# A change to a kernel

A Trainium2 kernel in Tile. Each change is traced through the code before it is run; then its result is given, and at the end why.

## The inputs

From the reference program:

~~~python
D_MODEL = 1024
BATCH = 1
SEQ = 256
DEPTH = 2
N_A_LAYERS = DEPTH // 2
N_B_LAYERS = DEPTH - N_A_LAYERS
EPS = 1e-6
PLE_DIM = 256
D_FF = ((8 * D_MODEL // 3 + 255) // 256) * 256
A_KEY_DIM = 128
A_HEADS = D_MODEL // A_KEY_DIM
A_VAL_DIM = D_MODEL // A_HEADS
A_WIDTH = A_HEADS * A_KEY_DIM
A_CHUNK = 64
B_HEADS = 16
B_NOPE = 128
B_ROPE = 64
B_VDIM = 128
B_Q_LORA = 512
B_KV_LORA = 256
Q_BLOCK = 128
ROPE_THETA = 10000.0
HEAD_DIM = 64
MOBA_HEADS = D_MODEL // (2 * HEAD_DIM)
NSA_HEADS = D_MODEL // (2 * HEAD_DIM)
NSA_KV_GROUPS = 2
NSA_HPG = NSA_HEADS // NSA_KV_GROUPS
MOBA_BLOCK = 256
MOBA_TOPK = 3
CMP_LEN = 32
CMP_STRIDE = 16
SLC_BLOCK = 64
SLC_TOPN = 16
WINDOW = 512
Q_CHUNK = 128
RMS_EPS = 1e-6
NEG = -1e9
FORCE_BONUS = 1e4
MOBA_W = MOBA_HEADS * HEAD_DIM
NSA_W = NSA_HEADS * HEAD_DIM
KV_W = NSA_KV_GROUPS * HEAD_DIM
SPLITS = [MOBA_W] * 4 + [NSA_W] + [KV_W] * 6 + [3 * NSA_HEADS] + [NSA_W]
D_IN = sum(SPLITS)
_drawn_inputs = setup_inputs
def setup_inputs(seed=0):
    out = dict(first_inputs(seed))
    for name, value in second_inputs(seed + 1).items():
        if name != "x":
            out[name + "_2"] = value
    return out
def setup_inputs(seed=0):
    import zlib
    import numpy as np
    out = dict(_drawn_inputs(seed))
    spreads = {}
    factors = {'a_out_gain': 4.461,
     'kv_norm_in': 8.0,
     'kv_latent_norm': 8.0,
     'b_q_norm': 8.0,
     'b_ada_2': 2.849,
     'pe_k_2': 8.0}
    for name, (base, spread) in spreads.items():
        noise = np.random.default_rng([zlib.crc32(name.encode()), seed]).standard_normal(out[name].shape)
        drawn = base * np.exp(spread * noise) if base else spread * noise
        out[name] = __import__('jax').numpy.asarray(drawn.astype(out[name].dtype))
    for name, factor in factors.items():
        out[name] = (out[name] * factor).astype(out[name].dtype)
    return out
~~~

## The kernel

This version passes the check below. Parts that the changes do not touch are left out, as marked.

~~~python
import math
from contextlib import ExitStack, contextmanager
import numpy as np
import concourse.bass as bass
import concourse.tile as tile
from concourse import bass_isa
from concourse import mybir
from concourse._compat import with_exitstack
F32 = mybir.dt.float32
F32R = mybir.dt.float32r
BF = mybir.dt.bfloat16
I32 = mybir.dt.int32
AF = mybir.ActivationFunctionType
OP = mybir.AluOpType
AX = mybir.AxisListType
D = 1024
FF = 2816
EPS = 1e-6
BIG = 2.0 ** 100
NEGM = -1e30
# ... lines 21 to 27 stand in the diff
    1036831949, 1033475085, 1030116802, 1026341397, 1023510243, 1019364175, 1016180025, 1012562930,
    1008981770, 1005959600, 1001931932, 998911607, 995049016, 991652109, 988353832, 984533390,
    981668463, 977573004, 974350870, 970790693, 967166816, 964208661, 960132947, 957076594]
C_DIST, C_DISTC, C_OKC, C_INVF, C_SGN, C_ID, C_MASK, C_COLS = (
    0, 384, 414, 416, 417, 418, 546, 1314)
def constants():
    c = np.zeros((128, C_COLS), np.float32)
    p = np.arange(128)
    c[:, C_ID:C_ID + 128] = np.eye(128)
    s, t = p[:, None], p[None, :]
    for i, m in enumerate((1, 2, 4, 8, 16)):
        c[:, C_MASK + 128 * i:C_MASK + 128 * (i + 1)] = (
            (s // (2 * m) == t // (2 * m)) & (s % (2 * m) < m) & (t % (2 * m) >= m))
    c[:, C_MASK + 640:C_MASK + 768] = s == t
    for m in (32, 64):
        c[:, C_MASK + 512:C_MASK + 640] += (
            (s // (2 * m) == t // (2 * m)) & (s % (2 * m) < m) & (t % (2 * m) >= m))
    q, k = p[:, None], p[None, :]
    c[:, C_DIST:C_DIST + 128] = c[:, C_DIST + 256:C_DIST + 384] = np.where(q >= k, q - k, BIG)
    c[:, C_DIST + 128:C_DIST + 256] = q + 128 - k
# ... lines 48 to 55 left out
class Step:
    __slots__ = ("load", "tok", "joint", "first", "grp")
    def __init__(self, load, tok, joint, first, grp):
        self.load, self.tok, self.joint, self.first, self.grp = load, tok, joint, first, grp
class Builder:
    def __init__(self, ctx, tc, a, stop=None):
        self.tc, self.nc, self.a, self.stop = tc, tc.nc, a, stop
        pool = lambda n, b, **k: ctx.enter_context(tc.tile_pool(name=n, bufs=b, **k))
        self.const = pool("const", 1)
        self.rawp = pool("raw", 3)
        self.whip = pool("whi", 7)
        self.wlop = pool("wlo", 7)
        self.t4p = pool("t4", 15)
        self.t2p = pool("t2", 5)
        self.h32p = pool("h32", 2)
        self.junkp = pool("junk", 1)
        self.t1p = pool("t1", 3)
        self.pp = pool("P", 4)
        self.ptp = pool("PT", 2)
        self.biasp = pool("bias", 2)
        self.smallp = pool("small", 12)
        self.miscp = pool("misc", 1)
# ... lines 78 to 84 stand in the diff
        return self.t4p.tile([128, 1024], dt, name=name, tag="t4")
    def t4v(self, k, dt=F32, name="t4"):
        return self.t4(dt, name).rearrange("p (k n) -> p k n", k=k)
    def t4hl(self, name):
        return [self.t4v(4, F32R, name) for _ in range(2)]
    def t2(self, dt=F32, name="t2"):
        return self.t2p.tile([128, 512], dt, name=name, tag="t2")
    def t1(self, dt=F32, name="t1"):
        return self.t1p.tile([128, 256], dt, name=name, tag="t1")
    def prob(self):
        return self.pp.tile([128, 416], F32, name="P", tag="P")
    def small(self, n, name="sm"):
        return self.smallp.tile([128, 16], F32, name=name, tag="sm")[:, :n]
    def acc(self):
        return self.accp.tile([128, 512], F32, name="acc", tag="acc")
    def att(self):
        return self.attp.tile([128, 512], F32, name="att", tag="att")
    def tr(self):
        return self.attp.tile([128, 512], F32, name="tr", tag="att")
    def unit(self, parts, nk, n, order=None, spare=False, pool=False):
        nc = self.nc
        raw = self.rawp.tile([128, 2048], F32, name="raw", tag="raw")[:, :nk * n].rearrange("p (k n) -> p k n", k=nk)
        for view, ap in parts:
            nc.sync.dma_start(out=view(raw), in_=ap)
        if self.then:
            self.then()
            self.then = None
        per = max(1, 1024 // n)
        out = []
        for k in range(0, nk, per):
            m = min(per, nk - k)
            hl = [p.tile([128, 1024], F32R, name=g, tag=g)[:, :m * n].rearrange("p (k n) -> p k n", k=m)
                  for p, g in (((self.t4p, "t4"),) * 2 if spare else ((self.whip, "whi"), (self.wlop, "wlo")))]
            for src, dst in order or [(lambda r: r,) * 2]:
                x = src(raw[:, k:k + m])
                nc.scalar.copy(out=dst(hl[0]), in_=x)
                (nc.gpsimd if pool else nc.vector).tensor_tensor(out=dst(hl[1]), in0=x, in1=dst(hl[0]), op=OP.subtract)
            out += [[x[:, i] for x in hl] for i in range(m)]
        return out
    def kunit(self, w, k0, nk, c0, n, **how):
        ap = w[k0 * 128:(k0 + nk) * 128, c0:c0 + n].rearrange("(k p) n -> p k n", p=128)
        return self.unit([(lambda r: r, ap)], nk, n, **how)
    @staticmethod
    def cols(w, s):
        return [x[:, s] for x in w]
    def mm3(self, out, l, r, first, last):
        self.poll()
        self.clock += 3 * (r[0].free_size() + 32)
        for i, (x, y) in enumerate(((0, 0), (0, 1), (1, 0))):
            self.nc.tensor.matmul(out, lhsT=l[x], rhs=r[y], start=first and i == 0, stop=last and i == 2)
    def mm(self, out, l, r, start=True, stop=True):
        self.clock += 4 * r.free_size() * max(l.shape[0], 64) * max(l.free_size(), 64) // 128 ** 2
        self.nc.tensor.matmul(out, lhsT=l, rhs=r, start=start, stop=stop)
    def add(self, load=None, tok=None, joint=None, first=None):
        self.steps.append(Step(load, tok, joint, first, self.grp))
    @contextmanager
    def group(self, on=True):
        self.ngrp += 1
        keep, self.grp = self.grp, self.ngrp if on else self.grp
        yield
        self.grp = keep
    def later(self, fn, age=1):
        self.dq.append([age, fn])
# ... lines 148 to 153 stand in the diff
        keep, self.inside = self.inside, True
        job[2]()
        self.inside = keep
    def poll(self):
        while not self.inside and self.jobs and min(j[0] for j in self.jobs) <= self.clock:
            self.run_job()
    def until(self, done):
        while not done():
            self.run_job()
    def event(self):
        due = [d for d in self.dq if d[0] <= 0]
        self.dq = [[d[0] - 1, d[1]] for d in self.dq if d[0] > 0]
        for _, fn in due:
            fn()
    def weave(self, main, extra):
        keep, self.steps = self.steps, []
        main()
        ms, self.steps = self.steps, []
        extra()
        es, n = self.steps, len(ms) - 4
        self.steps = keep
        k = 0
        for i, m in enumerate(ms):
            self.steps.append(m)
            while k < len(es) and (k + 1) * n <= (i + 1) * len(es) + n // 2:
                self.steps.append(es[k])
                k += 1
    def flush(self):
        st, W, wait = self.steps, {}, []
        n = len(st)
        def load(j):
            if j < n:
                W[j] = st[j].load() if st[j].load else None
# ... lines 187 to 201 left out
        for j in range(AHEAD):
            load(j)
        for i in range(n):
            g = st[i].grp
# ... lines 206 to 209 left out
            load(i + AHEAD)
            wait.append(i)
            last = g is not None and (i + 1 == n or st[i + 1].grp != g)
            while wait and (last or len(wait) > LAG) and (last or g is None or st[wait[0]].grp != g):
# ... lines 214 to 220 left out
        self.until(lambda: not self.jobs)
# ... lines 222 to 266 left out
    def after(self, t, g, nxt):
# ... lines 268 to 274 left out
        if nxt == "final":
            if t == 0 and g == 0:
                self.fn = self.t4(name="fn")
                nc.scalar.dma_start(out=self.fn, in_=self.a["final_norm"][None, :].to_broadcast([128, D]))
            nc.vector.tensor_tensor(out=X[:, s], in0=X[:, s], in1=self.fn[:, s], op=OP.mult)
# ... lines 280 to 295 left out
        if nxt != "plain":
            xs = self.src[t] = self.t4(name="xs")
# ... lines 298 to 343 left out
    def ffn(self, l, j, nxt, r=None):
# ... lines 345 to 347 left out
        S = {} if r is None else r
# ... lines 349 to 359 left out
        for c in range(6):
            n = 512 if c < 5 else 256
            nk = 1024 // n
            for k0 in range(0, 8, nk):
                def load(c=c, k0=k0, n=n, nk=nk):
                    parts = []
                    for g in range(2):
                        ap = w1[k0 * 128:(k0 + nk) * 128, g * FF + c * 512:g * FF + c * 512 + n]
                        parts.append((lambda r, g=g: r.rearrange("p k (g n) -> p k g n", g=2)[:, :, g],
                                      ap.rearrange("(k p) n -> p k n", p=128)))
                    return self.unit(parts, nk, 2 * n)
                def tok(t, w, c=c, k0=k0, n=n, nk=nk):
                    if k0 == 0:
                        ps = [self.acc() for _ in range(2 * n // 512)]
                        S["ps", t] = ps, [ps[0][:, :n], ps[-1][:, -n:]]
                    banks, gu = S["ps", t]
                    for k in range(nk):
                        for g, ps in enumerate(banks):
                            self.mm3(ps, self.tsl(self.hT, k0 + k, t), self.cols(w[k], slice(g * 512, (g + 1) * 512)),
                                     k0 + k == 0, k0 + k == 7)
                    if k0 + nk == 8:
# ... lines 381 to 386 left out
                with self.group(c == 0 and k0 < 2 * nk):
                    self.add(load, tok, first=first if c == 0 and k0 == 0 and r is None else None)
        self.out_proj(22, lambda kp: self.kunit(w2, kp * 2, 2, 0, D), aT, self.residual(0.5, nxt))
    def residual(self, f, nxt="plain"):
        def fin(t, ps):
# ... lines 392 to 400 left out
        return fin
    def out_proj(self, nk, load, aT, fin, last=2):
        S = {}
        for kp in range(nk // 2):
            def tok(t, w, kp=kp):
                if kp == 0:
                    S[t] = [self.acc() for _ in range(2)]
                end = kp == nk // 2 - 1
                for g, k in ((0, 0), (0, 1), (1, 0), (1, 1)) if end else ((0, 0), (1, 0), (0, 1), (1, 1)):
                    self.mm3(S[t][g], aT(kp * 2 + k, t), self.cols(w[k], slice(g * 512, (g + 1) * 512)),
                                 kp == 0 and k == 0, end and k == 1)
                if end:
                    with self.tc.high_priority(offset=60):
                        fin(t, S[t])
            if kp == nk // 2 - last:
                self.ngrp += 1
            keep, self.grp = self.grp, self.ngrp if kp >= nk // 2 - last else self.grp
            self.add(lambda kp=kp: load(kp), tok)
            self.grp = keep
    def act_gemm(self, w, c0, n, fin, first=None, K=8, h=None, **how):
        S = {}
        h = h or (lambda k, t: self.tsl(self.hT, k, t))
        per = min(K, 2048 // n)
        k0 = 0
        while k0 < K:
            nk = min(per, K - k0)
            def tok(t, wt, k0=k0, nk=nk):
                if k0 == 0:
                    S[t] = self.acc()
                for k in range(nk):
                    self.mm3(S[t][:, :n], h(k0 + k, t), wt[k],
                             k0 + k == 0, k0 + k == K - 1)
                if k0 + nk == K:
                    with self.tc.high_priority(offset=60):
                        fin(t, S[t])
            self.add(lambda k0=k0, nk=nk: self.kunit(w, k0, nk, c0, n, **how), tok,
                     first=first if k0 == 0 else None)
            k0 += nk
    def ple(self, l, nxt):
        nc, a = self.nc, self.a
        S = {}
        gains = self.gcol("norm_gains", l * 32 + 24, 8)
        def load_in():
            S["p"] = self.t4(name="pt")[:, :512].rearrange("p (t n) -> p t n", t=2)
            nc.scalar.dma_start(out=S["p"], in_=a["p"][l, 0].rearrange("(t p) n -> p t n", p=128))
            S["pT"] = self.t4v(4, F32R, "pT")
            return self.kunit(a["ple_w_in"][l], 0, 2, 0, D)
# ... lines 448 to 456 left out
        def tok_in(t, w):
            S["in", t] = self.t4(name="pin")
            ps = [self.acc() for _ in range(2)]
            for g in range(2):
                s = slice(g * 512, (g + 1) * 512)
                for k in range(2):
                    self.mm3(ps[g], [x[:, k] for x in S["pT", t]], self.cols(w[k], s), k == 0, k == 1)
                nc.scalar.copy(out=S["in", t][:, s], in_=ps[g])
        def fin(g):
# ... lines 466 to 475 left out
        self.add(load_in, tok_in, first=first_in)
        with self.group():
            self.act_gemm(a["ple_w_gate"][l], 0, 512, fin(0), first=first)
            self.act_gemm(a["ple_w_gate"][l], 512, 512, fin(1), spare=True)
# ... lines 480 to 493 left out
    def hgrn(self):
        nc, a = self.nc, self.a
        w = a["a_w_in"][0]
        S = {"v": {}, "sg": {}, "fqk": {}, "og": {}}
        gains = self.gcol("norm_gains", 8, 8)
        def load_masks(_):
            mt = self.t4(name="masks")[:, :768]
# ... lines 501 to 514 left out
        def feat(hg, h2, kind):
            def joint(wt):
                if kind == "f" and h2 == 0:
                    S["fqk"][hg] = [self.t4v(4, name=n) for n in ("F", "q", "k")]
                fqk = S["fqk"][hg]
                ps = self.acc()
                for i in range(2):
                    for k in range(8):
                        self.mm3(ps[:, i * 256:(i + 1) * 256], self.cols(wt[k], slice(i * 128, (i + 1) * 128)),
                                 [x[:, k] for x in self.hT], k == 0, k == 7)
                psv = ps.rearrange("p (h n) -> p h n", h=2)
                hs = slice(2 * h2, 2 * h2 + 2)
                if kind == "q":
                    nc.scalar.activation(out=fqk[1][:, hs], in_=psv, func=AF.Copy, scale=128.0 ** -0.5)
                    return
                nc.scalar.activation(out=fqk[0][:, hs], in_=psv, func=AF.Sigmoid)
                nc.scalar.activation(out=fqk[2][:, hs], in_=psv, func=AF.Sigmoid, scale=-1.0)
                lb = self.lb
                for i in range(2):
                    h = hg * 4 + 2 * h2 + i
                    nc.vector.tensor_scalar(out=fqk[0][:, 2 * h2 + i], in0=fqk[0][:, 2 * h2 + i],
                                            scalar1=lb[:, 8 + h:9 + h], scalar2=lb[:, h:h + 1],
                                            op0=OP.mult, op1=OP.add)
                    nc.vector.tensor_scalar(out=fqk[2][:, 2 * h2 + i], in0=fqk[2][:, 2 * h2 + i],
                                            scalar1=lb[:, 8 + h:9 + h], scalar2=None, op0=OP.mult)
            return joint
        def chain(hg):
            fqk = S["fqk"][hg]
            F, A, B = (x.rearrange("p h n -> p (h n)") for x in fqk)
            accs = [self.t2(name="sT") for _ in range(2)]
# ... lines 545 to 633 left out
        for hg in range(2):
            for kind, c0 in (("f", 1024), ("q", 0)):
                for h2 in range(2):
                    self.add(lambda c=c0 + hg * 512 + h2 * 256: self.kunit(w, 0, 8, c, 256), None, feat(hg, h2, kind))
            self.add(None, None, lambda _, hg=hg: chain(hg))
            if hg == 0:
                self.add(None, None, lambda _: outs(0))
        self.act_gemm(w, 2560, 512, fin_v(1))
        self.act_gemm(w, 3584, 512, fin_g(1))
        self.add(None, None, lambda _: outs(1))
        self.out_proj(8, lambda kp: self.kunit(a["a_w_out"][0], kp * 2, 2, 0, D),
                      lambda k, t: self.tsl(S["og"][k // 4], k % 4, t), self.residual(1.0))
    def rope_tables(self):
# ... lines 647 to 656 left out
        for name, turn in (("cosT", 0.25), ("sinT", 0.0)):
# ... lines 658 to 669 left out
            tabs.append(r)
# ... lines 671 to 681 left out
    def shared_kv(self):
        nc, a, const = self.nc, self.a, self.const
        S = {}
# ... lines 685 to 693 left out
        def fin(t, ps):
# ... lines 695 to 708 left out
        with self.group():
            self.act_gemm(a["kv_w_down"], 0, 320, fin, first=first, h=lambda k, t: self.tsl(kvT[k // 4 * 4], k % 4, t))
# ... lines 711 to 729 left out
    def pT_of(self, P):
        nc = self.nc
        self.clock += 3 * 256
# ... lines 733 to 738 left out
    def mla(self):
        nc, a = self.nc, self.a
        S = {}
        gains = self.gcol("norm_gains", 32 + 8, 8)
        cqT = [x[:, 0:4] for x in self.hT]
        def make_mask(_):
            cmask = S["mask"] = self.t4(name="cmask")[:, :384]
# ... lines 746 to 756 left out
        def kv_up(g):
            def tok(t, w):
                if t == 0:
                    S["V", g] = self.t4(name="V").rearrange("p (t n) -> p t n", t=2)
# ... lines 761 to 765 left out
            def joint(w):
                KT = S["K", g] = self.t4(name="KT").rearrange("p (h n) -> p h n", h=4)
                for h2 in range(2):
                    ps = self.acc()
                    for i in range(2):
                        for k in range(2):
                            c = (2 * h2 + i) * 256
                            self.mm3(ps[:, i * 256:(i + 1) * 256], self.cols(w[k], slice(c, c + 128)),
                                     [x[:, k] for x in self.ckvT], k == 0, k == 1)
                    nc.vector.tensor_copy(out=KT[:, 2 * h2:2 * h2 + 2], in_=ps.rearrange("p (h n) -> p h n", h=2))
            return tok, joint
        def load_q(c0):
# ... lines 778 to 780 left out
            ap = a["b_w_uq"][0][:, c0:c0 + 384].rearrange("(k p) n -> p k n", p=128)
            return self.unit([(lambda r: r, ap)], 4, 384, order)
        def q_up(g, h2):
            def joint(w):
                qT = self.t2(name="qT").rearrange("p (h n) -> p h n", h=2)
                ps = self.acc()
                for i in range(2):
                    for k in range(4):
                        self.mm3(ps[:, i * 256:(i + 1) * 256], self.cols(w[k], slice(i * 128, i * 128 + 128)),
# ... lines 790 to 792 left out
                for k in range(4):
                    self.mm3(pr, self.cols(w[k], slice(256, 384)), [x[:, k] for x in cqT], k == 0, k == 3)
                qr = self.t1(name="qr")
                self.rope(pr, scale, qr)
                self.at(READY, lambda: attend(g, h2, qT, qr))
            return joint
        def attend(g, h2, qT, qr):
            KT, V = S["K", g], S["V", g]
            ps = [self.att()[:, :384] for _ in range(2)]
            rows = [slice(i * 64, (i + 1) * 64) for i in range(2)]
            for t, o, nk in ((0, 0, 128), (1, 128, 256)):
                s = slice(t * 128, (t + 1) * 128)
                for i in range(2):
                    self.mm(ps[i][:, o:o + nk], qT[:, i, s], KT[:, 2 * h2 + i, :nk], True, False)
# ... lines 807 to 811 left out
            def turn():
                PT.extend(self.pT_of(p) for p in P)
                self.at(TURNED, out)
            def out():
                po = self.att().rearrange("p (h n) -> p h n", h=2)
                for i in range(2):
                    vs = slice((2 * h2 + i) * 128, (2 * h2 + i + 1) * 128)
                    self.mm(po[:, i], V[:, 0, vs], PT[i][:, 0:256], True, False)
                    self.mm(po[:, i, 128:], V[:, 1, vs], PT[i][:, 256:384], False, True)
                if h2 == 0:
                    S["o", g] = self.t4hl("oT")
                self.split(po, [x[:, 2 * h2:2 * h2 + 2] for x in S["o", g]])
                S["done", g * 2 + h2] = True
            self.at(SOFT, turn)
        def up(g):
            tok, joint = kv_up(g)
            self.add(lambda: self.kunit(a["kv_w_up"], 0, 2, g * 1024, 1024), tok, joint)
# ... lines 829 to 833 left out
        for g in range(4):
            if g > 1:
                up(g)
            for h2 in range(2):
                self.add(lambda g=g, h2=h2: load_q(g * 768 + h2 * 384), None, q_up(g, h2))
# ... lines 839 to 841 left out
        self.out_proj(16, lambda kp: self.kunit(a["b_w_out"][0], kp * 2, 2, 0, D), oT, self.residual(1.0))
# ... lines 843 to 846 left out
    def ada(self, l):
        nc, a = self.nc, self.a
        S = {}
        w = a["w_ada_2"][l]
        def load(c, kp):
            if c == 0 and kp == 0:
                S["acc"] = {}
            if kp == 0:
                S["acc"][c] = self.t4(name="ada")
# ... lines 856 to 869 left out
        def total(c):
            tot = self.t4(name="tot")
            nc.gpsimd.partition_all_reduce(tot, S["acc"][c], 128, bass_isa.ReduceOp.add)
            if c == 2:
                GP = self.t4(name="GP")
# ... lines 875 to 886 left out
        for c in range(3):
            for kp in range(4):
                self.add(lambda c=c, kp=kp: load(c, kp), None, joint(c, kp))
            self.add(None, None, lambda _, c=c: total(c))
    def bias(self, slope):
        b = self.biasp.tile([128, 416], F32, name="bias", tag="bias")[:, :414]
        self.nc.gpsimd.tensor_scalar(out=b, in0=self.C[:, C_DIST:C_DIST + 414], scalar1=-(2.0 ** -(slope + 1)),
                                     scalar2=1.0, op0=OP.mult, op1=OP.mult)
        return b
    def scores(self, ps, q, k, more=0):
        for t, o, nk in ((0, 0, 128 + more), (1, 128 + more, 256 + more)):
            for p, x, y in zip(ps, q, k):
                self.mm(p[:, o:o + nk], x[:, t * 128:(t + 1) * 128], y[:, :nk])
    def layer2(self, l):
        nc, a = self.nc, self.a
        w, w_out = a["w_in_2"][l], a["w_out_2"][l]
        S = {}
        fm = {}
        def first(t):
            G, sh, _ = self.mod[l]
            self.norm(t, G, sh)
        def fin_vm(t, ps):
            if t == 0:
                S["vm"] = self.t4(name="vm").rearrange("p (t n) -> p t n", t=2)
            nc.vector.tensor_copy(out=S["vm"][:, t], in_=ps)
# ... lines 912 to 917 stand in the diff
                    S["vv", t] = self.acc()
                for k in range(nk):
                    self.mm3(S["vv", t][:, :304].rearrange("p (b n) -> p b n", b=2), self.tsl(self.hT, k0 + k, t),
                             [bass.AP(tensor=x.tensor, offset=x[:, 128:].offset, ap=[list(x.ap[0]), [256, 2], [1, 152]])
                              for x in wt[k]], k0 + k == 0, k0 + k == 7)
                if k0 == 6:
                    vv = S["v", t] = self.t2(name="vsw")
                    nc.vector.tensor_copy(out=vv[:, :304], in_=S["vv", t][:, :304])
                    gt = S["gt", t] = self.miscp.tile([128, 24], F32, name="gates", tag=f"gates{t}")
                    nc.scalar.activation(out=gt, in_=S["vv", t][:, 280:304], func=AF.Sigmoid)
            def joint(wt, k0=k0, nk=nk):
                if k0 == 0:
                    S["kk"] = [self.att() for _ in range(2)]
                for k in range(nk):
                    for i in range(2):
# ... lines 933 to 945 stand in the diff
                for k in range(8):
                    self.mm3(ps[:, i * 256:(i + 1) * 256], self.cols(wt[k], slice(i * 128, (i + 1) * 128)),
                             [x[:, k] for x in self.hT], k == 0, k == 7)
            return ps.rearrange("p (h n) -> p h n", h=2)
        def pair_unit(c0):
            parts, order = [], []
            for g in range(2):
                parts.append((lambda r, g=g: r[:, :, g * 128:(g + 1) * 128],
                              w[:, c0 + g * 256:c0 + g * 256 + 128].rearrange("(k p) n -> p k n", p=128)))
                order.append((lambda r, g=g: r[:, :, g * 128:(g + 1) * 128].rearrange("p k (i n) -> p k i n", i=2),
                              lambda r, g=g: r.rearrange("p k (i g n) -> p k i g n", g=2, i=2)[:, :, :, g]))
            return self.unit(parts, 8, 256, order)
        def load_cmp():
            S["w1"] = []
            w2 = S["w2"] = self.miscp.tile([128, 128], F32, name="w2", tag="w2")
            for b, (n1, n2) in enumerate((("w_ck1_2", "w_ck2_2"), ("w_cv1_2", "w_cv2_2"))):
                w1 = self.t4(name="w1").rearrange("p (j n) -> p j n", j=16)
                nc.scalar.dma_start(out=w1, in_=a[n1][l].rearrange("(j p) n -> p j n", p=128))
# ... lines 964 to 969 stand in the diff
            wins = []
            for b, pe in enumerate(("pe_k_2", "pe_v_2")):
                KD = self.t4(name="KD")[:, :514].rearrange("p (g n) -> p g n", g=2)
                for g in range(2):
                    src = ps[g * 64:(g + 1) * 64, b]
                    nc.scalar.copy(out=KD[0:64, g, 1:257], in_=src)
                    nc.scalar.copy(out=KD[64:128, g, 0:256], in_=src)
                kv = KD[:, :, 1:257].rearrange("p g (i j two) -> p g i j two", i=16, two=2)[:, :, :, :, 0]
                W = self.t2(name="win").rearrange("p (a j g i) -> p a j g i", a=2, j=8, g=2)
                for h in range(2):
                    for g in range(2):
                        nc.vector.tensor_tensor(
                            out=W[:, h, :, g].rearrange("p j i -> p i j"), in0=kv[:, g],
                            in1=self.gcol(pe, l * 16 + 8 * h, 8)[:, None, :].to_broadcast([128, 16, 8]), op=OP.add)
                wins.append(W)
            self.at(WINS, lambda: hidden(wins))
        rows = [slice(b * 64, (b + 1) * 64) for b in range(2)]
        def hidden(wins):
            pp = self.tr()[:, :30]
# ... lines 989 to 992 left out
                            j == 0, j == 15)
            u, z = [self.miscp.tile([128, 30], F32, name=n, tag=n) for n in ("gu", "gz")]
            nc.vector.tensor_copy(out=u, in_=pp)
            nc.vector.tensor_tensor(out=z, in0=u, in1=u, op=OP.mult)
            nc.vector.tensor_scalar(out=z, in0=z, scalar1=0.044715, scalar2=1.0, op0=OP.mult, op1=OP.add)
            nc.vector.tensor_tensor(out=z, in0=z, in1=u, op=OP.mult)
            nc.scalar.activation(out=z, in_=z, func=AF.Tanh, scale=math.sqrt(2.0 / math.pi))
            nc.vector.tensor_scalar(out=z, in0=z, scalar1=1.0, scalar2=0.5, op0=OP.add, op1=OP.mult)
            nc.vector.tensor_tensor(out=z, in0=z, in1=u, op=OP.mult)
            self.at(TURNED, lambda: keys_of(z))
        def keys_of(z):
            pc = self.tr()
            w2 = S["w2"]
            self.mm(pc[:, :30], w2[0:64], z[0:64])
            for g, r in enumerate(rows):
                nc.vector.tensor_copy(out=S["keys"][0][r, :15], in_=pc[r, g * 15:(g + 1) * 15])
            pv = self.tr()
            for g in range(2):
                self.mm(pv[:15, g * 64:(g + 1) * 64], z[64:128, g * 15:(g + 1) * 15], w2[64:128, 0:64])
# ... lines 1012 to 1018 stand in the diff
                if h2 == 0:
                    fm[name] = self.t4v(4, name=name)
                fn(fm[name][:, 2 * h2:2 * h2 + 2], ps)
            return joint
        def ev_q(o, ps):
            nc.scalar.activation(out=o, in_=ps, func=AF.Copy, scale=0.125)
        def ev_k(o, ps):
            nc.vector.tensor_copy(out=o, in_=ps)
        def ev_z(o, ps):
            nc.scalar.activation(out=o, in_=ps, func=AF.Silu)
        def put_y(k, po, z):
            if k % 4 == 0:
                S["y", k // 4] = self.t4hl("yT")
            y = self.t1(name="y32")
            nc.vector.tensor_tensor(out=y, in0=po, in1=z, op=OP.mult)
            self.split(y, [x[:, k % 4] for x in S["y", k // 4]])
            S["done", k] = True
        def moba(i):
            self.until(lambda: ("turned", 7 if i < 2 else i - 2) in S)
            q, k = fm["qm"], fm["km"]
            PT = []
            ps = [self.att()[:, :384] for _ in rows]
            self.scores(ps, [q[r, i] for r in rows], [k[r, i] for r in rows])
            with self.tc.high_priority(offset=AHEAD_OF):
                P = [self.softmax(ps[h], self.bias(2 * i + h)) for h in range(2)]
            vs = [slice((2 * i + h) * 64, (2 * i + h + 1) * 64) for h in range(2)]
            def turn():
                PT.extend(self.pT_of(p) for p in P)
                S["turned", i] = True
                self.at(TURNED, out)
            def out():
                po = self.att()[:, :256]
                for h, r in enumerate(rows):
                    self.mm(po[r], S["vm"][:, 0, vs[h]], PT[h][:, 0:256], True, False)
                for h, r in enumerate(rows):
                    self.mm(po[r, 128:], S["vm"][:, 1, vs[h]], PT[h][:, 256:384], False, True)
                put_y(i, po, fm["zm"][:, i])
            self.at(SOFT, turn)
        def nsa(i):
            self.until(lambda: "cmp" in S and (i == 0 or ("turned", 3 + i) in S))
            q = fm["qn"]
            vc = S["cmp"]
            bias = [self.bias(4 * g + i) for g in range(2)]
            rs, ri = [[self.small(6, n) for _ in rows] for n in ("rs6", "ri6")]
            Ps = [[self.prob() for _ in range(2)] for _ in rows]
            Pcs = [P[0][:, 384:414].rearrange("p (t n) -> p t n", t=2) for P in Ps]
            for b in range(2):
                ps = [self.att() for _ in rows]
                more = 15 * (b == 0)
                self.scores(ps, [q[r, i] for r in rows], [S["keys"][b][r] for r in rows], more)
                with self.tc.high_priority(offset=AHEAD_OF):
                    if b == 0:
                        for g in range(2):
                            mx = self.small(2, "mxc")
# ... lines 1073 to 1084 left out
                    nc.vector.tensor_tensor(out=ri[g][:, 4:6], in0=ri[g][:, 4:6], in1=self.C[:, C_OKC:C_OKC + 2],
                                            op=OP.mult)
                    rv = ri[g].rearrange("p (b t) -> p b t", t=2)
                    for t in range(2):
                        gt = S["gt", t][:, (4 * g + i) * 3:(4 * g + i) * 3 + 3]
                        nc.vector.tensor_tensor(out=rv[:, 0:2, t], in0=rv[:, 0:2, t], in1=gt[:, 1:3], op=OP.mult)
                        nc.vector.tensor_tensor(out=rv[:, 2:3, t], in0=rv[:, 2:3, t], in1=gt[:, 0:1], op=OP.mult)
                    for b in range(2):
                        self.scaled(Ps[g][b], ri[g][:, 2 * b:2 * b + 2])
                    nc.vector.tensor_tensor(out=Pcs[g], in0=Pcs[g], in1=ri[g][:, 4:6, None].to_broadcast([128, 2, 15]),
                                            op=OP.mult)
            O = {}
            def turn(b):
                O[b] = [self.pT_of(Ps[g][b]) for g in range(2)]
                if b == 0:
                    pt = self.tr()[:15].rearrange("p (g n) -> p g n", g=2)
                    for g in range(2):
                        for t in range(2):
                            nc.tensor.transpose(pt[:, g, t * 128:(t + 1) * 128], Pcs[g][:, t], self.idt)
                    O["c"] = self.t2(name="PTc").rearrange("p (g n) -> p g n", g=2)[:15]
                    nc.scalar.copy(out=O["c"], in_=pt)
                self.at(TURNED, lambda: out(b))
            def out(b):
                if b == 0:
                    O["po"] = self.att()[:, :256]
                po, PT = O["po"], O[b]
                vs = [slice(b * 152 + g * 64, b * 152 + (g + 1) * 64) for g in range(2)]
                for g, r in enumerate(rows):
                    self.mm(po[r], S["v", 0][:, vs[g]], PT[g][:, 0:256], b == 0, False)
                for g, r in enumerate(rows):
                    self.mm(po[r, 128:], S["v", 1][:, vs[g]], PT[g][:, 256:384], False, False)
                if b == 0:
                    turn(1)
                    S["turned", 4 + i] = True
                    return
                for g, r in enumerate(rows):
# ... lines 1121 to 1135 stand in the diff
                for g in range(2):
                    o = 512 + g * 256 + kp * 128
                    parts.append((lambda r, g=g: r[g * 64:(g + 1) * 64], w_out[o:o + 128].rearrange("(k p) n -> p k n", p=64)))
                return self.unit(parts, 2, D)
            return self.kunit(w_out, kp * 2 - 4, 2, 0, D, spare=True)
        def fin(t, ps):
            ss, z = self.small(2, "ssy"), []
            for g in range(2):
                junk = self.junkp.tile([128, 512], BF, name="junk", tag="junk")
                nc.scalar.activation(out=junk, in_=ps[g], func=AF.Square, scale=D ** -0.5, accum_out=ss[:, g:g + 1])
                z.append(self.t2(name="z"))
                nc.vector.tensor_tensor(out=z[g], in0=ps[g], in1=self.mod[l][2][:, g * 512:(g + 1) * 512], op=OP.mult)
            r = self.rsqrt((ss[:, 0:1], ss[:, 1:2]))
            for g in range(2):
                X = self.X[t][:, g * 512:(g + 1) * 512]
                nc.vector.scalar_tensor_tensor(out=X, in0=z[g], scalar=r, in1=X, op0=OP.mult, op1=OP.add)
                self.after(t, g, "out" if l else "pre")
# ... lines 1153 to 1159 stand in the diff
    b.out = out
    nc = tc.nc
    def done(name):
        if stop != name:
            return False
        b.flush()
        for t in range(2 if stop != "b1" else 0):
            nc.sync.dma_start(out=out[0, t * 128:(t + 1) * 128], in_=b.X[t])
        return True
    late = lambda f: (lambda: b.add(None, None, lambda _: f()))
    b.weave(lambda: b.ffn(0, 0, "pre"), lambda: [late(f)() for f in (b.setup_rest, b.lower_bounds)])
    if done("ffn00"):
        return
    b.hgrn()
    if done("mix0"):
        return
    b.weave(lambda: b.ffn(0, 1, "plain"), late(b.rope_tables))
    if done("ffn01"):
        return
# ... lines 1179 to 1182 left out
    b.add(None, None, lambda _: b.ada_start())
# ... lines 1184 to 1217 left out
~~~

## The check

Each version is built for the chip and then run in the instruction-level simulator with its race detector on. The run must end, and the outputs must be finite and agree with the reference within bounds. A version can fail by a data race, a semaphore race, a deadlock, NaN or inf, wrong values, a read of memory that it has not written, or a refusal by the build. The simulator fills memory that was never written with NaN and refuses most reads of bytes that still belong to an earlier tile. Tile gives a tile its slot at its first write; tiles of one tag take their slots in the order in which the code first writes them, while other ready work may be reordered; a deadlock over slots is found when the kernel is built. The race detector takes semaphore waits and drains, with what follows from them, as order. Queue order serves between TensorE's matmuls and transposes, except in the row-tile case below; on another engine it does not order a compute instruction's write after an earlier compute instruction's read, whatever the distance. It also counts as data races, when nothing orders them, two engines on one PSUM bank and 32-partition quadrant, reads included; two matmuls from different row tiles of one tiling mode into one bank and quadrant; and two Pool instructions in which different Q7 cores both read or both write the same 16 partitions, the cores being counted from each operand's start partition. A wait on an engine's compute instruction covers its earlier compute instructions. Most reads of SBUF or PSUM bytes last written under another tensor's name are refused, padding included.

## Change 1, to the kernel above

~~~diff
--- before.py
+++ after.py
@@ -21,7 +21,7 @@
 LAG = 1
 AHEAD = 2
 HPT = 60
-READY, SOFT, TURNED, WINS, SPACE = 9600, 16000, 4000, 20000, 19000
+READY, SOFT, TURNED, WINS, NSA, MOBA = 9600, 16000, 4000, 20000, 26000, 14000
 AHEAD_OF = 150
 INV_FREQ = [
     1065353216, 1061157137, 1058010522, 1054337179, 1050798235, 1047712803, 1043732615, 1040747895,
@@ -78,7 +78,7 @@
         self.modp = pool("mod", 2)
         self.accp, self.attp = [pool(n, 4, space=bass.MemoryType.PSUM) for n in ("acc", "att")]
         self.steps, self.grp, self.ngrp, self.dq = [], None, 0, []
-        self.clock, self.jobs, self.njobs, self.inside = 0, [], 0, False
+        self.clock, self.pace, self.jobs, self.njobs, self.inside = 0, 0, [], 0, False
         self.ss, self.r, self.src = {}, {}, {}
         self.setup()
     def t4(self, dt=F32, name="t4"):
@@ -148,6 +148,10 @@
     def at(self, cols, fn):
         self.njobs += 1
         self.jobs.append((self.clock + cols, self.njobs, fn))
+    def paced(self, cols, space, fn):
+        t = max(cols, self.pace - self.clock)
+        self.at(t, fn)
+        self.pace = self.clock + t + space
     def run_job(self):
         job = min(self.jobs, key=lambda j: j[:2])
         self.jobs.remove(job)
@@ -912,6 +916,8 @@
         self.ngrp += 1
         self.grp = self.ngrp
         self.act_gemm(w, 1024, 512, fin_vm, first=first)
+        self.grp = None
+        self.add(lambda: load_cmp(), None, lambda wt: cmp(wt))
         for k0, nk in ((0, 3), (3, 3), (6, 2)):
             def tok(t, wt, k0=k0, nk=nk):
                 if k0 == 0:
@@ -933,13 +939,9 @@
                         self.mm3(S["kk"][i][:, :256], self.cols(wt[k], slice(i * 256, i * 256 + 128)),
                                  [x[:, k0 + k] for x in self.hT], k0 + k == 0, k0 + k == 7)
                 if k0 == 6:
-                    keys = self.t4(name="keys")
-                    S["keys"] = keys[:, :271], keys[:, 512:768]
                     for i in range(2):
                         nc.scalar.copy(out=S["keys"][i][:, -256:], in_=S["kk"][i][:, :256])
             self.add(lambda k0=k0, nk=nk: self.kunit(w, k0, nk, 2816, 536), tok, joint)
-            if k0 == 0:
-                self.grp = None
         def two(wt):
             ps = self.acc()
             for i in range(2):
@@ -964,6 +966,8 @@
                 S["w1"].append(w1)
                 for i in range(2):
                     nc.scalar.dma_start(out=w2[b * 64:(b + 1) * 64, i * 64:(i + 1) * 64], in_=a[n2][l])
+            keys = self.t4(name="keys")
+            S["keys"] = keys[:, :271], keys[:, 512:768]
             return self.kunit(w, 0, 8, 2560, 256)
         def cmp(wt):
             ps = two(wt)
@@ -1012,7 +1016,6 @@
             vc = self.miscp.tile([16, 128], F32, name="vcmp", tag="vcmp")
             nc.vector.tensor_copy(out=vc[:15], in_=pv[:15, :128])
             S["cmp"] = vc
-        self.add(load_cmp, None, cmp)
         def feat(name, h2, fn):
             def joint(wt):
                 ps = two(wt)
@@ -1121,15 +1124,29 @@
                     self.mm(po[r], vc[:15, r], O["c"][:, g], False, True)
                 put_y(4 + i, po, fm["zn"][:, i])
             self.at(2 * SOFT, lambda: turn(0))
-        for h2 in range(2):
-            for nm, c0, ev in (("qn", 2048, ev_q), ("zn", 3352, ev_z)):
-                self.add(lambda c=c0 + h2 * 128: pair_unit(c), None, feat(nm, h2, ev))
-            self.add(None, None, lambda _, h2=h2: [self.at(READY + i * SPACE, lambda i=i: nsa(2 * h2 + i)) for i in range(2)])
-        for h2 in range(2):
-            for nm, c0, ev in (("qm", 0, ev_q), ("km", 512, ev_k), ("zm", 1536, ev_z)):
-                self.add(lambda c=c0 + h2 * 256: self.kunit(w, 0, 8, c, 256), None, feat(nm, h2, ev))
-            self.add(None, None, lambda _, h2=h2: [self.at(READY + i * SPACE // 2, lambda i=i: moba(2 * h2 + i))
-                                                   for i in range(2)])
+        def unit(nm, h2):
+            c0, ev = dict(qn=(2048, ev_q), zn=(3352, ev_z), qm=(0, ev_q), km=(512, ev_k), zm=(1536, ev_z))[nm]
+            if nm[1] == "n":
+                load = lambda: pair_unit(c0 + h2 * 128)
+            else:
+                load = lambda: self.kunit(w, 0, 8, c0 + h2 * 256, 256)
+            self.add(load, None, feat(nm, h2, ev))
+        def attentions(fn, h2, space):
+            self.add(None, None, lambda _: [self.paced(READY, space, lambda i=i: fn(2 * h2 + i)) for i in range(2)])
+        unit("qn", 0)
+        attentions(nsa, 0, NSA)
+        unit("qn", 1)
+        attentions(nsa, 1, NSA)
+        unit("zn", 0)
+        unit("qm", 0)
+        unit("km", 0)
+        attentions(moba, 0, MOBA)
+        unit("zn", 1)
+        unit("zm", 0)
+        unit("qm", 1)
+        unit("km", 1)
+        attentions(moba, 1, MOBA)
+        unit("zm", 1)
         def load_out(kp):
             if kp < 2:
                 parts = []
@@ -1153,7 +1170,7 @@
         def yT(k, t):
             self.until(lambda: ("done", (k + 4) % 8) in S)
             return self.tsl(S["y", 1 - k // 4], k % 4, t)
-        self.out_proj(8, load_out, yT, fin, 4)
+        self.out_proj(8, load_out, yT, fin, 3)
 @with_exitstack
 def kernel_body(ctx, tc, a, out, stop=None):
     b = Builder(ctx, tc, a, stop)
~~~

### Trace

1. Hunks in order.
- Constants: `SPACE` goes; `NSA, MOBA = 26000, 14000` come.
- State: `self.pace = 0` is added.
- `paced`: a job goes at `max(cols, pace - clock)`, then `pace` moves on.
- `cmp` step: moved ahead of the three 536-wide units. `grp` ends before it, so one unit leaves the group.
- `keys`: its `t4` tile is now named in `load_cmp`, not in the `k0 == 6` joint.
- Feature units: new order qn0, nsa 0/1, qn1, nsa 2/3, zn0, qm0, km0, moba 0/1, zn1, zm0, qm1, km1, moba 2/3, zm1.
- `out_proj(..., 3)`: the last three pairs are grouped instead of four.

2. The moved `cmp`. The closures `lambda: load_cmp()` and `lambda wt: cmp(wt)` resolve when the steps run, after the `def`s. `keys` is a tile handle only; its slot comes at the first write. `keys_of` writes columns 0:15 and the `k0 == 6` joint writes columns 15:271 and 512:768. Both precede `nsa(0)`: the 536 units cost 16·1008 + 16·864 = 29952 clock, `hidden` is due 20000 after `cmp`, `keys_of` 4000 after that, and `nsa` also runs `until "cmp" in S`. This closes.

3. PSUM under the move. `S["kk"]` holds two of the four `att` slots while `hidden` and `keys_of` take `pp`, `pc`, `pv`. By the time `pv` is written, `pp` has already been consumed by the copy into `u`, so a slot can return. No cycle shows.

4. Weight slots. A 536-wide unit takes 3 of the 7 `whi` slots; the group now holds 2 + 2, where it held 2 + 2 + 3. That is less pressure.

5. New order of zn. The consumer is `put_y(4 + i, po, fm["zn"][:, i])`, run by `out(1)` of each `nsa`. It has no `until` on zn. The writer of `zn[:, 2:4]` is `fn(fm[name][:, 2 * h2:2 * h2 + 2], ps)` at the end of the zn1 joint. In the old order, zn of a half was evacuated before that half's `nsa` jobs were even queued. Question: does the clock keep `out(1)` of `nsa(2)` behind zn1?

6. Costs.
- A feature unit is 16 `mm3` of 3·(256+32) = 864, so 13824, with a `poll` before each `mm3`.
- `nsa` scores: 2n per matmul, (286+542)·2 + (256+512)·2 = 3192.
- Each `turn`: 2·768 = 1536.
- `out(0)`: 2·512 + 2·256 = 1536, then `turn(1)` 1536.
- `out(1)`: 1536 + 512 = 2048.

Lines left out of `nsa` and `pT_of` could add clock, not remove any of this.

7. First trips, with clock 0 at the first nsa step. `nsa(0)` is due 9600, `nsa(1)` 35600, pace 61600. In qn1 the poll at 12·864 = 10368 runs `nsa(0)`, giving 13560; its `turn(0)` is due 45560. qn1 ends at 17016. The second step sets `nsa(2)` at 61600 and `nsa(3)` at 87600, pace 113600. zn0 ends at 30840.

8. Middle trips. In qm0, the poll at 30840 + 6·864 = 36024 runs `nsa(1)`. Its `until(("turned", 4) in S)` pulls `turn(0)` and `out(0)` of `nsa(0)` forward: 37560, 39096, 40632, with `out(1)` due 44632. Scores end at 43824. The next poll, 44688, runs `out(1)`: it reads `zn[:, 0]`, already written by zn0. Clock 46736; nine more products end qm0 at 54512. In km0 the poll at 54512 + 9·864 = 62288 runs `nsa(2)`, pulling `nsa(1)` forward: 63824, 65360, 66896, `out(1)` due 70896. Scores end at 70088 and `nsa(2)`'s own `turn(0)` is due 102088. The poll at 70952 runs `out(1)`, which reads `zn[:, 1]`, also written. Clock 73000; km0 ends at 78184.

9. zn1. The moba step queues jobs at 113600 and 127600. zn1 polls at 78184 + 864j. At j = 11 the clock is 87688, so `nsa(3)` (87600) runs. It needs `("turned", 6)`, and `until` ignores due times: `turn(0)` of `nsa(2)` runs though due 102088 (89224), then `out(0)` (90760) and `turn(1)` (92296), with its `out(1)` due 96296. `nsa(3)`'s scores end at 95488. Product 11 takes the clock to 96352, and the poll before product 12 finds 96296 due. `out(1)` of `nsa(2)` runs there, inside `two(wt)`.

10. At that point `fm["zn"]` exists, made by zn0 for all four k rows, so no `KeyError` stops the build. But `zn[:, 2]` is written only after product 15. `nc.vector.tensor_tensor(out=y, in0=po, in1=z, op=OP.mult)` is therefore traced ahead of its only writer. Tile derives order from the code order, so it makes the later Silu write wait behind this read, not the reverse. The bytes were never written under `zn`; the `t4` slot still carries an earlier tile's.

11. Robustness. The read is early if `nsa(3)` is polled at j ≤ 14; it lands at j = 11, about 2600 clock inside. Extra clock from unseen lines would move `nsa(3)` to an earlier product, which keeps the fault. The schedule is fixed in Python, so no engine timing can rescue it.

12. Remaining places. `nsa(3)`'s own `turn(0)` is due 127488, after zn1. For moba, `zm0`, `qm1` and `km1` lead the moba 0/1 and 2/3 scores respectively. `moba(3)`'s `put_y` needs zm1; `moba(2)` and `moba(3)` are queued only just before zm1, with 9600 + 16000 + 4000 ahead of their `out` unless an `until` pulls them, so that risk is secondary. The `t4` total cannot be formed with lines left out.

13. Weighing. The space and closure changes close. The certain fault is the read of `zn[:, 2]` by `nsa(2)` before zn1 is evacuated. The forecast is that the simulator will refuse this as a read of bytes not written under that tile; NaN values would follow only if the read were let through.

Verdict before the run: it reads memory that it has not written, or goes out of bounds (chance of passing: 7 in 100).

### Result

The version read memory that it had not written, or went out of bounds.

~~~text
RuntimeError: Attempt to read data for sbuf tensor zn_10365 (id: 1623) accessed memory that's potentially conflicting with
  - t4_9506 (line 116, id: 1499)
~~~

## Trying a fix

Steps 9 and 10 found this fault. The tensor zn_10365 is `fm["zn"]`, read by `put_y` before zn1 fills it; t4_9506 (line 116) is the slot's earlier tile. The repair traces `unit("zn", 1)` before `nsa(3)` can pull `nsa(2)` forward: it goes directly after zn0.

~~~diff
--- before.py
+++ after.py
@@ -1139,8 +1139,8 @@
         attentions(nsa, 1, NSA)
         unit("zn", 0)
+        unit("zn", 1)
         unit("qm", 0)
         unit("km", 0)
         attentions(moba, 0, MOBA)
-        unit("zn", 1)
         unit("zm", 0)
         unit("qm", 1)
~~~

zn1 now runs from clock 30840 to about 54512, while `nsa(3)`, which pulls `nsa(2)` forward, is due at 87600. km0 takes zn1's old place and ends near 101856, so `moba(0)` stays at 113600 and the later order holds. No tile is added, and qm and km start later. The t4 order changes where `S["y", 1]` now precedes qm. A fault hidden behind the first, in zm timing or t4 slots near `out_proj`, is the main remaining risk. Chance of passing: 83 in 100.

The patched version passed the check.

The run confirms that tracing zn1 directly after zn0 removes the early read, and it showed no hidden slot or zm fault; the patched version was not run on a chip. The sentence before the run that `S["y", 1]` "now precedes qm" is false as a difference. In change 1, `out(1)` of `nsa(0)` already ran at product 7 of qm0, before qm was first written. The patch moves it into zn1, and the order of first writes among zn, `S["y", 1]`, qm and km stays the same. It is a cure: row 2 is written before the read. It gives up the change's place for zn1, behind `attentions(moba, 0, MOBA)`. Protection still rests on due times; a readiness test on zn in `out(1)` would be another place to mend. Such a test would have to queue the job again when zn is not ready: `until` runs only jobs, and zn1 is a step, so `until` cannot bring it forward.

## Why change 1 failed

The rule is the check's: most reads of bytes of a slot that still hold another tile's data are refused, and the multiply's read here is one of them. In the kernel before the change, qn and zn of a half preceded that half's `nsa` jobs, so program order alone protected `put_y`.

A chip would give wrong values: Tile orders by code order, so the multiply would take stale bytes and the Silu would come later (not run).

The trace in hindsight. The forecast was right. Steps 9 and 10 decided it, and the recount of steps 6 to 9 from the printed formulas agrees. The message names the tile and not the row, so row 2 is by count.

Step 12 is false in "`zm0`, `qm1` and `km1` lead the moba 0/1 and 2/3 scores respectively". zn1 ends at 98400 + 4·864 = 101856. In zm0 the poll at 101856 + 14·864 = 113952 meets `moba(0)`, due 113600, so its scores fall inside zm0, before the last two products. They need only qm0 and km0. In the patched version km0 ends at 101856 instead, and the same count holds.

Steps 2 and 6 rest partly on left-out lines of `hidden`, `nsa` and `pT_of`. The failing result settles that a read of zn came early, and the patched version that tracing zn1 earlier removes it.

To carry over. When units are reordered under a clocked job queue, find each job's reads and check what keeps it behind the unit that writes them: a guard, or only a due time. Count with every `until`, which runs jobs before they are due.
